# A change to a kernel

A Trainium2 kernel in Tile. Each change is traced through the code before it is run; then its result is given, and at the end why.

## The inputs

From the reference program:

~~~python
D_MODEL = 1024
BATCH = 1
SEQ = 256
DEPTH = 2
HEAD_DIM = 64
D_RNN = D_MODEL // 2
H_RNN = D_RNN // HEAD_DIM
RNN_BLOCK = D_RNN // H_RNN
CONV_W = 4
RG_C = 8.0
H_FOX = (D_MODEL // 2) // HEAD_DIM
FOX_W = H_FOX * HEAD_DIM
H_SB = D_MODEL // HEAD_DIM
SB_W = H_SB * HEAD_DIM
D_FF = 11 * D_MODEL // 4
Q_BLOCK = 128
RMS_EPS = 1e-6
N_EVEN = (DEPTH + 1) // 2
N_ODD = DEPTH // 2
HY_IN = 2 * D_RNN + 3 * FOX_W + H_FOX
HY_MIX = D_RNN + FOX_W
GRID_W = 64
CTX_LEN = 256
A_HEADS = 8
A_KV_HEADS = 2
A_WINDOW = 128
A_BLOCK = 128
B_HEADS = 8
NA_ROWS = 8
NA_COLS = 16
QA_W = A_HEADS * HEAD_DIM
KVA_W = A_KV_HEADS * HEAD_DIM
QKVB_W = B_HEADS * HEAD_DIM
EVEN_SPLITS = (QA_W, QA_W + KVA_W, QA_W + 2 * KVA_W, QA_W + 2 * KVA_W + QKVB_W, QA_W + 2 * KVA_W + 2 * QKVB_W)
EVEN_IN = QA_W + 2 * KVA_W + 3 * QKVB_W
EVEN_OUT = (A_HEADS + B_HEADS) * HEAD_DIM
C_HEADS = 16
C_Q_RANK = 384
C_KV_RANK = 256
C_NOPE = 64
C_ROPE = 32
C_V = 64
C_IN = C_Q_RANK + C_KV_RANK + C_ROPE
def setup_inputs(seed=0):
    out = dict(first_inputs(seed))
    for name, value in second_inputs(seed + 1).items():
        if name != "x":
            out[name + "_2"] = value
    return out
def setup_inputs(seed=0):
    import zlib
    import numpy as np
    out = dict(_drawn_inputs(seed))
    spreads = {}
    factors = {'rg_conv_b': 2.921,
     'rg_gate_b': 8.0,
     'fox_qk_norm': 4.707,
     'norm_mix_2': 8.0,
     'a_q_norm_2': 8.0,
     'a_k_norm_2': 8.0,
     'a_sink_2': 8.0,
     'b_q_norm_2': 8.0,
     'b_k_norm_2': 8.0,
     'b_rpb_2': 8.0,
     'o_qa_norm_2': 8.0,
     'o_kva_norm_2': 7.807,
     'o_qn_nope_2': 8.0,
     'o_qn_rope_2': 8.0,
     'o_kn_nope_2': 8.0,
     'o_kn_rope_2': 8.0}
    for name, (base, spread) in spreads.items():
        noise = np.random.default_rng([zlib.crc32(name.encode()), seed]).standard_normal(out[name].shape)
        drawn = base * np.exp(spread * noise) if base else spread * noise
        out[name] = jnp.asarray(drawn.astype(out[name].dtype))
    for name, factor in factors.items():
        out[name] = (out[name] * factor).astype(out[name].dtype)
    return out
~~~

## The kernel

This version passes the check below. Parts that the changes do not touch are left out, as marked.

~~~python
from contextlib import ExitStack, nullcontext
import numpy as np
import concourse.bass as bass
import concourse.tile as tile
from concourse import mybir
F32 = mybir.dt.float32
F32R = mybir.dt.float32r
I32 = mybir.dt.int32
AF = mybir.ActivationFunctionType
ALU = mybir.AluOpType
AX = mybir.AxisListType
PSUM = bass.MemoryType.PSUM
P = 128
D = 1024
T = 256
FF = 2816
UNIT = 1024
# ... lines 18 to 22 left out
def _pack_a(w, blocks, groups):
    v = w.reshape(-1, P, w.shape[1])
    parts = []
    for n0, nw in blocks:
        k0 = 0
# ... lines 28 to 37 left out
    for _, nw in blocks:
# ... lines 39 to 83 left out
def _const_table():
    cols, at = [], {}
    def put(name, a):
        at[name] = sum(x.shape[1] for x in cols), a.shape[1]
# ... lines 88 to 99 left out
    for t in range(2):
        pos = t * P + p
        row, col = pos // 64, pos % 64
        for nm, hd in (("a", 32), ("m", 16)):
# ... lines 104 to 112 left out
def _small_tables(i):
# ... lines 114 to 122 left out
    def row(name, a):
        a = np.asarray(a, np.float32).reshape(1, -1)
        _ROWS[name] = sum(x.shape[1] for x in rows), a.shape[1]
        rows.append(a)
# ... lines 127 to 152 left out
    c0 = np.clip(c - 8, 0, 48)
# ... lines 154 to 208 left out
class _Kernel:
    def __init__(self, ctx, tc, aps, stages=None, dump=None):
        self.ctx, self.tc, self.nc, self.aps = ctx, tc, tc.nc, aps
# ... lines 212 to 218 left out
    def pool(self, stack, name, bufs=1, **kw):
        return stack.enter_context(self.tc.tile_pool(name=name, bufs=bufs, reuse_waits="tile", **kw))
# ... lines 221 to 226 left out
    def row(self, name):
        o, n = _ROWS[name]
        return self.rows[:, o : o + n]
    def bank(self, tag="mm"):
        return self.ps.tile([P, 512], F32, tag=tag, name=f"{self.phase}_{tag}", bufs=2 if tag == "tr" else 6)
    def evac(self, dst, src):
        self.flip ^= 1
        if self.flip:
            self.nc.scalar.copy(dst, src)
        else:
            self.nc.vector.tensor_copy(dst, src)
    def split(self, hi, lo, src):
        self.last_hi = self.nc.scalar.copy(hi, src)
        self.last_lo = self.nc.vector.tensor_tensor(lo, src, hi.bitcast(F32), ALU.subtract)
    def rsqrt(self, ss, n, scale, eps):
        v = self.sm.tile([P, 16], F32, tag="rs_v", name="rs_v")[:, :n]
        self.nc.vector.tensor_scalar(v, ss, scale, eps, ALU.mult, ALU.add)
        return self.rsqrt_of(v, n)
    def rsqrt_of(self, v, n):
# ... lines 246 to 255 left out
        for _ in range(1 if self.logs else 3):
# ... lines 257 to 260 left out
    def use_logs(self):
        self.logs = True
        with self.tc.issue_after(self.silu.ins) if self.silu is not None else nullcontext():
            self.nc.scalar.preload_act_table_set("natural_log_exp_and_others")
    def bcast_row(self, src, tag="bc", pool=None, bufs=1):
        t = (pool or self.bc).tile([P, D], F32, tag=tag, name=tag, bufs=bufs)
        self.nc.gpsimd.dma_start(t[:], src.broadcast_to([P, D]))
        return t
    def weights(self, stack, name, raws, slots, ahead, stages):
        self.raws, self.slots, self.ahead = raws, slots, ahead
# ... lines 271 to 277 stand in the diff
            name, off, kc, n = self.plan[k]
            raw = self.wp.tile([P, UNIT], F32, tag=f"raw{k % self.raws}", name="raw")
            self.nc.sync.dma_start(raw[:, : kc * n], self.aps[name][:, off : off + kc * n])
            self.raw.append(raw)
    def splits(self, upto):
        while len(self.units) < min(len(self.plan), self.freed + self.slots, upto):
            self.loads()
            k = len(self.units)
            _, _, kc, n = self.plan[k]
# ... lines 287 to 293 stand in the diff
        assert self.plan[self.taken] == (name, off, kc, n), (self.plan[self.taken], (name, off, kc, n))
        self.taken += 1
        self.splits(self.taken + self.ahead)
        return tuple(x.rearrange("p (k n) -> p k n", k=kc) for x in self.units[self.taken - 1])
    def free(self, units):
        self.freed += units
    def mm3(self, out, s, m, first, last):
# ... lines 301 to 303 left out
        self.last_mm = nc.tensor.matmul(out, s[0], m[1], start=False, stop=last)
    def mms(self, out, x, t, k0, w, first, last):
# ... lines 306 to 308 left out
        for kc in range(n):
            s = [h[:, k0 + kc, t * P : (t + 1) * P] for h in x]
            self.mm3(out, s, [h[:, kc, :] for h in w], first and kc == 0, last and kc == n - 1)
    def lin_a(self, name, off, blocks, groups, x, toks, consume, head=0, tail=0, each=None):
        for bi, (_, nw) in enumerate(blocks):
            tt = list(toks(bi) if callable(toks) else toks)
            ps = {t: self.bank() for t in tt}
            units, k0 = [], 0
            for g in groups:
                units.append((off, k0, g))
                off += g * nw
                k0 += g
            nu = len(units)
            lead = head if bi == 0 else 0
            cut = nu - tail if bi == len(blocks) - 1 else nu
            runs = [units[:lead]] if lead else []
            runs += [[u] for u in units[lead:cut]]
            if cut < nu:
                runs.append(units[max(cut, lead) :])
            for run in runs:
                w = [self.wload(name, o, g, nw) for o, _, g in run]
                if each:
                    each(bi, self.last_lo)
                with ExitStack() as order:
                    for t in tt:
                        for (_, k, g), ww in zip(run, w):
                            self.mms(ps[t][:, :nw], x, t, k, ww, k == 0, k + g == k0)
                        if t == tt[-1]:
                            self.free(len(run))
                        if run[-1] is units[-1]:
                            consume(bi, t, ps[t])
                        if len(run) > 1:
                            order.enter_context(self.tc.issue_after(self.last_mm.ins))
        return off
    def lin_k(self, name, x, consume):
        ps = [[self.bank() for _ in range(2)] for _ in range(2)]
# ... lines 345 to 353 left out
    def unit_b(self, name, u, x, nt):
        w = [self.wload(name, (2 * u + i) * UNIT, 4, 256) for i in range(2)]
        if nt == 256:
            b = self.bank()
            outs = [b[:, :256], b[:, 256:]]
        else:
            outs = [self.bank()[:, :], self.bank()[:, :]]
        for c in range(2):
            for kc in range(8):
                s = [h[:, kc % 4, c * P : (c + 1) * P] for h in w[kc // 4]]
                self.mm3(outs[c], s, [h[:, kc, :nt] for h in x], kc == 0, kc == 7)
                if c and kc % 4 == 3:
                    self.free(1)
        return b if nt == 256 else outs
    def head_b(self, name, pairs, x, tiles=2):
        ws = [[self.wload(name, (4 * u + k) * UNIT, 4, 256) for k in range(4)] for u in range(pairs)]
        for t in range(tiles):
            for u in range(pairs):
                b = self.bank()
# ... lines 373 to 376 left out
                    self.free(4)
                yield t, u, b
    def norms(self, xs, mods, dst):
        with ExitStack() as st:
            pool = self.nrm or self.pool(st, "nrm")
# ... lines 382 to 395 stand in the diff
            c = slice(512 * i, 512 * i + 512)
            ins = nc.vector.scalar_tensor_tensor(y[:, c], xt[:, c], r, gain[:, c], ALU.mult, ALU.mult)
# ... lines 398 to 403 stand in the diff
            b = self.bank("tr")
            for j in range(n):
                self.nc.tensor.transpose(b[:, j * P : (j + 1) * P], y[:, (h + j) * P : (h + j + 1) * P], self.cst("ident"))
            src = b[:, : n * P].rearrange("p (k n) -> p k n", k=n)
            self.split(dst[0][:, h : h + n, c0 : c0 + P], dst[1][:, h : h + n, c0 : c0 + P], src)
    def act_pair(self, pool, chunks, nt, tag):
        return [pool.tile([P, chunks, nt], F32R, tag=f"{tag}{s}", name=f"{tag}{s}") for s in "hl"]
    def head_rstd(self, src, nh, hd, mult=1.0):
        sq = self.wk.tile([P, 512], F32, tag="sq", name="sq")
        self.nc.scalar.activation(sq[:, : nh * hd], src, AF.Square)
        ss = self.sm.tile([P, 16], F32, tag="hss", name="hss")
        self.nc.vector.tensor_reduce(
            ss[:, :nh], sq[:, : nh * hd].rearrange("p (h d) -> p h d", h=nh), AX.X, ALU.add
        )
        f = 1.0 / (mult * mult)
        return self.rsqrt(ss[:, :nh], nh, f / hd, EPS * f)
    def scale_heads(self, dst, src, r, nh, hd):
        self.nc.vector.tensor_tensor(
            dst, src.rearrange("p (h d) -> p h d", h=nh), r.unsqueeze(2).to_broadcast([P, nh, hd]), ALU.mult
        )
    def softmax(self, srcs, n, masks=None, scale=1.0, sink=None):
        nc, g = self.nc, len(srcs)
        m = self.sm.tile([P, 4], F32, tag="sm_m", name="sm_m")[:, :g]
        z = self.sm.tile([P, 4], F32, tag="sm_z", name="sm_z")[:, :g]
        p = self.at.tile([P, 2, self.pn], F32, tag="p", name="p", bufs=self.pbufs)
        if masks is not None:
            s = p
            for i in range(g):
                nc.vector.tensor_tensor_reduce(
                    s[:, i, :n], srcs[i], masks[i], 1.0, -3e38, ALU.add, ALU.max, accum_out=m[:, i : i + 1]
                )
            srcs = [s[:, i, :n] for i in range(g)]
        else:
            for i in range(g):
                nc.vector.tensor_reduce(m[:, i : i + 1], srcs[i], AX.X, ALU.max)
        if sink is not None:
            nc.vector.tensor_tensor(m, m, sink.to_broadcast([P, g]), ALU.max)
        nm = self.sm.tile([P, 4], F32, tag="sm_n", name="sm_n")[:, :g]
        nc.vector.tensor_scalar(nm, m, -scale, None, ALU.mult)
        for i in range(g):
            nc.scalar.activation(
                p[:, i, :n], srcs[i], AF.Exp, bias=nm[:, i : i + 1], scale=scale, accum_out=z[:, i : i + 1]
            )
        if sink is not None:
            e = self.sm.tile([P, 4], F32, tag="sm_e", name="sm_e")[:, :g]
            nc.vector.tensor_tensor(e, nm, sink.to_broadcast([P, g]), ALU.add)
            nc.scalar.activation(e, e, AF.Exp)
            nc.vector.tensor_tensor(z, z, e, ALU.add)
        r = self.sm.tile([P, 4], F32, tag="sm_r", name="sm_r")[:, :g]
        nc.vector.reciprocal(r, z)
        for i in range(g):
            nc.vector.tensor_scalar(p[:, i, :n], p[:, i, :n], r[:, i : i + 1], None, ALU.mult)
        return p
    def p_t(self, dst, src, nk, qt, act=False):
        b = self.bank("tr")
        for j in range(nk):
            self.nc.tensor.transpose(b[:, j * P : (j + 1) * P], src[:, j * P : (j + 1) * P], self.cst("ident"))
        evac = self.nc.scalar.copy if act else self.evac
        evac(dst[:, :nk, qt * P : (qt + 1) * P], b[:, : nk * P].rearrange("p (k n) -> p k n", k=nk))
    def pv(self, dst, chunk, c0, v, pts, causal=False):
        nk = pts[0].shape[1]
        b = self.bank()
        for kt in range(nk):
            q0 = P * kt if causal else 0
            for h in range(2):
                self.nc.tensor.matmul(
                    b[64 * h : 64 * h + 64, q0:256], v(h, kt), pts[h][:, kt, q0:], start=kt == 0, stop=kt == nk - 1
                )
        self.split(dst[0][:, chunk, c0 : c0 + 256], dst[1][:, chunk, c0 : c0 + 256], b[:, :256])
    def filler(self, ins=None, n=1):
        if ins is None:
            for _ in self.fill:
                pass
        else:
# ... lines 478 to 489 stand in the diff
                self.fill = self.adaln(self.pool(st, f"ad{l}{j}"), part)
            g = self.act_pair(big, 22, T, "g")
            head = 2
            for t, u, ps in self.head_b(f"fin{l}{j}", head, h):
                s = fw.tile([P, 512], F32, tag="s", name="s")
                nc.scalar.activation(s[:, :256], ps[:, :256], AF.Silu)
                nc.vector.tensor_tensor(s[:, 256:], ps[:, 256:], s[:, :256], ALU.mult)
                b = self.bank("tr")
                for k in range(2):
                    nc.tensor.transpose(b[:, k * P : (k + 1) * P], s[:, 256 + k * P : 256 + (k + 1) * P], self.cst("ident"))
                d = [x[:, 2 * u : 2 * u + 2, t * P : (t + 1) * P] for x in g]
                self.split(d[0], d[1], b[:, :256].rearrange("p (k n) -> p k n", k=2))
            for u in range(head, 11):
                a = self.unit_b(f"fin{l}{j}", 2 * u, h, T)
                b = self.unit_b(f"fin{l}{j}", 2 * u + 1, h, T)
                s = fw.tile([P, 512], F32, tag="s", name="s")
                self.silu = nc.scalar.activation(s[:], a[:], AF.Silu)
                ins = nc.vector.tensor_tensor(s[:], b[:], s[:], ALU.mult)
# ... lines 508 to 515 stand in the diff
            self.lin_a(f"fout{l}{j}", 0, _halves(D), G22, g, range(2), consume, tail=4, each=lambda bi, ins: bi or self.filler(ins))
            self.filler()
    def add_x(self, xs):
        def consume(bi, t, ps):
            v = xs[t][:, 512 * bi : 512 * bi + 512]
            self.nc.vector.tensor_tensor(v, ps[:], v, ALU.add)
        return consume
    def add_gated(self, xs, gates):
        def consume(bi, t, ps):
            c = slice(512 * bi, 512 * bi + 512)
            v = self.wk.tile([P, 512], F32, tag="sq", name="sq")
            self.nc.vector.tensor_tensor(v[:], ps[:], gates[t // 2][:, c], ALU.mult)
            self.nc.vector.tensor_tensor(xs[t][:, c], xs[t][:, c], v[:], ALU.add)
        return consume
    def hybrid(self):
        nc = self.nc
        with ExitStack() as st:
            big = self.pool(st, "hy")
            st2 = st.enter_context(ExitStack())
            rg = self.pool(st2, "hyrg")
            self.pn, self.pbufs = T, 2
            gain = self.bcast_row(self.aps["rows1"][4:5, :])
# ... lines 538 to 540 left out
            nc.gpsimd.dma_start(gw[:], self.aps["gatew"].rearrange("p (a b c) -> p a b c", a=2, b=4))
# ... lines 542 to 544 left out
            at = self.at = self.pool(st, "hyat", 2)
            gq = rg.tile([P, 1], F32, name="gq")
            nc.vector.tensor_tensor(gq[:], self.col("foxq"), self.cst("eighth")[:, :1], ALU.mult)
            def heads(g, t, ps):
                rs = self.head_rstd(ps[:], 8, 64)
                tok = at.tile([P, 8, 66], F32, tag="tok", name="tok")
                self.scale_heads(tok[:, :, :64], ps[:], rs, 8, 64)
                c = ct[:, t, 4 * g : 4 * g + 4].unsqueeze(2)
                nc.vector.tensor_copy(tok[:, :4, 64:65], c)
                nc.vector.tensor_scalar(tok[:, 4:, 65:66], c, -1.0, None, ALU.mult)
                nc.gpsimd.memset(tok[:, :4, 65:66], 1.0)
                nc.gpsimd.memset(tok[:, 4:, 64:65], 1.0)
                for k in range(2):
                    b = self.bank("tr")
                    for j in range(4):
                        nc.tensor.transpose(b[:66, j * P : (j + 1) * P], tok[:, 4 * k + j, :], self.cst("ident"))
                    dst = tt[k][:, 4 * g : 4 * g + 4, t * P : (t + 1) * P]
                    src = b[:66, :].rearrange("p (k n) -> p k n", k=4)
                    if k:
                        nc.scalar.activation(dst, src, AF.Copy, scale=self.col("foxk")[:66])
                    else:
                        nc.vector.tensor_scalar(dst, src, gq[:66], None, ALU.mult)
# ... lines 567 to 681 left out
    def stick(self):
        nc = self.nc
        with ExitStack() as st:
# ... lines 685 to 701 left out
            def weights(b, nh, n):
# ... lines 703 to 705 left out
                be = self.at.tile([P, 516], F32, tag="be", name="be")
                al = self.at.tile([P, 512], F32, tag="al", name="al")
                pr = self.at.tile([P, 512], F32, tag="pr", name="pr")
# ... lines 709 to 712 left out
                pv = pr[:].rearrange("p (k n) -> p k n", k=nh)
# ... lines 714 to 719 left out
            for g in range(2):
                self.lin_a(
# ... lines 722 to 728 left out
                    head=0 if g else 4,
# ... lines 730 to 744 left out
                for kk in range(0, 4, 2):
# ... lines 746 to 754 left out
                    for k in range(kk, kk + 2):
                        hd = 8 * g + 2 * k
# ... lines 757 to 765 left out
    def adaln(self, ad, part):
        nc, l = self.nc, part // 2
        js = range(24 * (part % 2), 24 * (part % 2) + 24)
        nconds = 2 if js[0] < 16 or l == 0 else 1
        s = ad.tile([P, nconds, D], F32, name="ad_s")
        nc.gpsimd.dma_start(s[:], self.aps["cond"][:nconds].unsqueeze(0).broadcast_to([P, nconds, D]))
        step = 2 if nconds == 2 else 1
        raws = []
        def load():
            k = len(raws)
            if step * k < len(js):
                raws.append(ad.tile([P, step, D], F32, tag="raw", name="ad_raw", bufs=2))
                off = (js[0] + step * k) * D
                src = self.aps[f"ada{l}"][:, off : off + step * D]
# ... lines 780 to 785 left out
        for i, j in enumerate(js):
            nc_j = 2 if l == 0 or j < 16 else 1
            for c in range(nc_j):
                raw = raws[i // step][:, i % step, :]
                junk = raw if c == nc_j - 1 else ad.tile([P, D], F32, tag="junk", name="ad_junk")[:]
                nc.vector.tensor_tensor_reduce(
                    junk,
                    raw,
# ... lines 794 to 798 left out
                    accum_out=self.modc[l][c][:, j : j + 1],
# ... lines 800 to 803 left out
        if part % 2:
            for c in range(2):
                n = 48 if l == 0 or c == 0 else 16
                b = self.bank("tr")
                nc.tensor.transpose(b[:n, :P], self.modc[l][c][:, :n], self.cst("ident"))
                rows = ad.tile([48, P], F32, tag="adb", name="adb")
                nc.gpsimd.dma_start(rows[:n], self.aps[f"adab{l}"].rearrange("o (a b) -> (o a) b", b=P)[:n])
                nc.vector.tensor_tensor(rows[:n], b[:n, :P], rows[:n], ALU.add)
                nc.gpsimd.dma_start(self.mod[l][c : c + 1, : n * P].rearrange("o (a b) -> (o a) b", b=P), rows[:n])
            yield
    def mod_rows(self, pool, l, c, which, nrm, tag=None):
# ... lines 815 to 821 stand in the diff
        return g, sh
    def gate_row(self, l, c, which, pool=None, tag=None):
        return self.bcast_row(self.mod[l][c : c + 1, D * which : D * which + D], tag or f"g{c}", pool)
    def context(self, part):
        if part == 0:
            self.c = [self.br.tile([P, D], F32, tag=f"c{t}", name=f"c{t}") for t in range(2)]
            for t in range(2):
                self.nc.gpsimd.dma_start(self.c[t][:], self.aps["ctx"][t * P : (t + 1) * P, :])
            self.rows_c = self.mod_rows(self.br, 0, 1, 0, 0, "")
        else:
            self.hc = self.act_pair(self.hp, 8, T, "h")
            for t in range(2):
                self.norm(self.nrm, self.c[t], self.rows_c[0], self.hc, t * P, self.rows_c[1])
            self.rows_x = self.mod_rows(self.br, 0, 0, 0, 0, "")
    def rope_tab(self, nm, row, hd):
        nc = self.nc
        out = []
        g = self.row(row)
        q = hd // 4
        gs = g.rearrange("p (a b c) -> p a b c", a=2, b=2)
        for t in range(2):
            c = self.xp.tile([P, hd], F32, name=f"rc{row}{t}")
            s = self.xp.tile([P, 2, 2, q], F32, name=f"rs{row}{t}")
# ... lines 845 to 848 left out
            out.append((c, s))
        return out
    def rope(self, dst, y, tab, nh, hd):
        nc = self.nc
        c, s = tab
        q = hd // 4
        tmp = self.w2.tile([P, 512], F32, tag="rtmp", name="rtmp")[:, : nh * hd]
# ... lines 856 to 864 left out
        nc.vector.tensor_tensor(dst, y, c[:].unsqueeze(1).to_broadcast([P, nh, hd]), ALU.mult)
        nc.vector.tensor_tensor(dst, dst, tmp.rearrange("p (h d) -> p h d", h=nh), ALU.add)
    def tables(self, pool):
        self.xp = pool
        n = self.aps["srow"].shape[1]
        self.rows = pool.tile([P, n], F32, name="rows")
        self.nc.gpsimd.dma_start(self.rows[:], self.aps["srow"].broadcast_to([P, n]))
        n = _CONST.shape[1] - _NC1
        self.const2 = pool.tile([P, n], F32, name="const2")
        self.nc.gpsimd.dma_start(self.const2[:], self.aps["const"][:, _NC1:])
    def even(self):
        nc = self.nc
        xs = self.x + self.c
        with ExitStack() as st:
# ... lines 879 to 883 left out
            qa = big.tile([P, 4, 2 * T], F32, name="qa")
            qb = big.tile([P, 4, 2 * T], F32, name="qb")
            kb = big.tile([P, 4, 2 * T], F32, name="kb")
            ka = big.tile([P, 2, 2 * T], F32, name="ka")
            va = big.tile([P, 4, P], F32, name="va")
            vb = big.tile([P, 4, 512], F32, name="vb")
            rq = self.rope_tab("a", "aq", 64)
            rk = self.rope_tab("a", "ak", 64)
            s2 = st.enter_context(ExitStack())
            self.w2 = self.pool(s2, "evw", 2)
            def spread(dst, y, n, t, g):
                b = self.bank("tr")
                for k in range(n):
                    nc.tensor.transpose(b[:, k * P : (k + 1) * P], y[:, k * P : (k + 1) * P], self.cst("ident"))
                d = dst[:, :n, t * P : (t + 1) * P]
# ... lines 899 to 903 left out
            def consume(bi, t, ps):
                if bi == 4:
                    self.evac(vb[:, t, :], ps[:])
                    return
                if bi == 1:
                    self.evac(va[:, t, :], ps[:, P : 2 * P])
# ... lines 910 to 917 left out
                    spread(ka, y[:].rearrange("p a b c -> p (a b c)"), 2, t, None if t < 2 else "ak")
# ... lines 919 to 923 left out
                if bi == 0 and t < 2:
                    z = self.w2.tile([P, 8, 64], F32, tag="tz", name="tz")
                    self.rope(z[:], y[:], rq[t], 8, 64)
                    y, g = z, None
                spread({0: qa, 2: qb, 3: kb}[bi], y[:].rearrange("p h d -> p (h d)"), 4, t, g)
# ... lines 929 to 935 stand in the diff
            bias = [self.br.tile([P, 2, 512], F32, tag=f"c{k}", name="bias") for k in range(2)]
# ... lines 937 to 990 stand in the diff
        xs = self.x + (self.c if l == 0 else [])
        nt, per = P * len(xs), 8 if l == 0 else 16
        with ExitStack() as st:
            def rest():
                return self.pool(st, f"ml{l}", 2), self.pool(st, f"mw{l}", 2), self.pool(st, f"mg{l}")
            if l == 0:
                big, fw, self.bc = rest()
            h = self.act_pair(self.pool(st, f"mh{l}"), 8, nt, "h")
            self.norms(xs, lambda p, c: self.mod_rows(p, l, c, 3, 2 + l), h)
            if l:
                big, fw, self.bc = rest()
            gates = [self.gate_row(l, c, 5) for c in range(len(xs) // 2)]
            if l == 0 and self.modc is not None:
                self.fill = self.adaln(self.pool(st, "ad3"), 3)
            for q in range(32 // per):
                g = self.act_pair(big, per, nt, "g")
                head = 0
                if q == 0:
                    head = 1
                    for t, u, ps in self.head_b(f"w1{l}", head, h, len(xs)):
# ... lines 1011 to 1013 left out
                        b = self.bank("tr")
# ... lines 1015 to 1017 left out
                        self.split(d[0], d[1], b[:].rearrange("p (k n) -> p k n", k=4))
                for u in range(2 * head, per // 2):
                    b = self.unit_b(f"w1{l}", q * per // 2 + u, h, nt)
                    self.filler(self.last_lo, 3)
                    for k, src in enumerate([b[:]] if nt == 256 else b):
# ... lines 1023 to 1026 left out
                        if nt == 256:
                            d = [x[:, 2 * u : 2 * u + 2, :] for x in g]
                            self.split(d[0], d[1], s[:].rearrange("p (k n) -> p k n", k=2))
                        else:
                            self.split(g[0][:, 2 * u + k, :], g[1][:, 2 * u + k, :], s[:])
                for e in range(per // 8):
                    gg = [x[:, 8 * e : 8 * e + 8, :] for x in g]
                    self.lin_a(
# ... lines 1035 to 1040 left out
                        self.add_gated(xs, gates),
# ... lines 1042 to 1044 left out
    def odd(self):
        nc = self.nc
        xs = self.x + self.c
        with ExitStack() as st:
# ... lines 1049 to 1052 left out
            self.bc = self.pool(st, "odg")
# ... lines 1054 to 1059 left out
            def latent(ps, n, row, dst, t):
                y = pw.tile([P, 384], F32, tag="ly", name="ly")
                ss = self.sm.tile([P, 1], F32, tag="ss", name="ss")
                nc.scalar.activation(y[:, :n], ps, AF.Square, accum_out=ss[:])
                r = self.rsqrt(ss[:], 1, 1.0 / n, EPS)
                nc.vector.scalar_tensor_tensor(y[:, :n], ps, r, self.row(row), ALU.mult, ALU.mult)
                self.to_t(y, n // P, dst, t * P)
            def c_in(bi, t, ps):
                if bi == 0:
                    latent(ps[:, :384], 384, "qa", cq, t)
# ... lines 1070 to 1075 left out
                    self.rope(kr[:, t : t + 1, :], y[:], rk[t], 1, 32)
                else:
                    nc.vector.tensor_tensor(kr[:, t, :], y[:, 0, :], self.row("kr"), ALU.mult)
            with ExitStack() as s2:
                h = self.act_pair(self.pool(s2, "odh"), 8, 2 * T, "h")
# ... lines 1081 to 1087 stand in the diff
                b = self.bank("tr")
                for k in range(4):
                    nc.tensor.transpose(b[:96, k * P : (k + 1) * P], src[:, k, :], self.cst("ident"))
                nc.scalar.activation(
                    dst[:, :, c0 : c0 + P],
# ... lines 1093 to 1096 left out
            def project(hq):
                qt = pq.tile([96, 4, T], F32, tag="qT", name="qT")
                kt = pq.tile([96, 4, 2 * T], F32, tag="kT", name="kT")
                kv = pq.tile([P, 4, 512], F32, tag="kv", name="kv")
                q = at.tile([P, 2, 384], F32, tag="q", name="q", bufs=1)
                sq = at.tile([P, 4, 256], F32, tag="osq", name="osq", bufs=1)
                self.lin_a(
                    "ukv", hq * 2 * 512, [(0, 512)], (2,), ck, range(4), lambda bi, t, ps: nc.scalar.copy(kv[:, t, :], ps[:])
                )
                kn = kv[:, :, :256]
                nc.scalar.activation(sq[:], kn, AF.Square)
                v = self.sm.tile([P, 16], F32, tag="hss", name="hss")
                nc.vector.tensor_reduce(v[:], sq[:].rearrange("p t (h d) -> p (t h) d", h=4), AX.X, ALU.add)
                r = self.rsqrt(v[:], 16, 1.0 / 64, EPS)
                tk = at.tile([P, 4, 4, 96], F32, tag="tk", name="tk", bufs=1)
# ... lines 1112 to 1119 left out
                self.lin_a(
                    "uq", hq * 3 * 384, [(0, 384)], GUQ, cq, range(2), lambda bi, t, ps: nc.scalar.copy(q[:, t, :], ps[:, :384])
                )
                s = sq[:].rearrange("p a b -> p (a b)")[:, :768].rearrange("p (t n) -> p t n", t=2)
                nc.scalar.activation(s, q[:], AF.Square)
# ... lines 1125 to 1130 left out
                tq = at.tile([P, 2, 4, 96], F32, tag="tq", name="tq", bufs=1)
                y = at.tile([P, 2, 4, 32], F32, tag="yqr", name="yqr", bufs=1)
                for o, n, dst in ((0, 64, tq[:, :, :, :64]), (4, 32, y[:])):
                    src = q[:, :, 64 * o : 64 * o + 4 * n].rearrange("p t (h d) -> p t h d", h=4)
                    nc.vector.tensor_tensor(
                        dst, src, r[:, :, o : o + 4].unsqueeze(3).to_broadcast([P, 2, 4, n]), ALU.mult
# ... lines 1137 to 1140 left out
                for t in range(4):
                    heads_t(kt, tk[:, t], t * P, "mk")
                yield
                for t in range(2):
                    heads_t(qt, tq[:, t], t * P, "mq")
                yield qt, kt, kv
            def probs(qt_, kt_, hd):
                srcs = []
                for qt in range(2):
                    b = self.bank()
                    nc.tensor.matmul(b[:], qt_[:, hd, qt * P : (qt + 1) * P], kt_[:, hd, :], start=True, stop=True)
                    srcs.append(b[:])
                return self.softmax(srcs, 512, None, 96.0**-0.5)
            pts = [None, None]
            def values(p, kv, hd):
                k = hd % 2
                pts[k] = at.tile([P, 4, T], F32, tag=f"pt{k}", name="pt", bufs=1)
                for qt in range(2):
                    self.p_t(pts[k], p[:, qt, :], 4, qt, True)
                if k:
# ... lines 1161 to 1186 stand in the diff
        nc, ctx, a = self.nc, self.ctx, self.aps
        on = lambda s: self.stages is None or s in self.stages
        self.ps = self.pool(ctx, "ps", space=PSUM)
        cp = self.pool(ctx, "cp")
        self.xp = cp
# ... lines 1192 to 1207 left out
        one = [x for x in names if x[:3] in ("ffn", "mix")]
        two = names[len(one) :]
        right = ctx.enter_context(ExitStack())
# ... lines 1211 to 1213 left out
        with ExitStack() as st:
            self.hp = self.pool(st, "hp1")
            self.bc = self.pool(st, "bc1")
            self.nrm = self.pool(st, "nrm1")
            self.weights(right, "wp1", 4, 8, 4, one)
            for self.phase in one:
                l, j = int(self.phase[3]), int(self.phase[-1])
                if self.phase == "mix0":
                    self.hybrid()
                elif self.phase == "mix1":
                    self.stick()
                elif self.phase != "ffn11" or not on("even"):
# ... lines 1226 to 1233 stand in the diff
                self.context(1)
            right.close()
            self.use_logs()
            pool = self.pool(right, "c", side="right")
            self.c = [pool.tile([P, D], F32, name=f"c{t}") for t in range(2)]
# ... lines 1239 to 1244 left out
        self.nrm = None
        for self.phase in two:
            if self.phase == "odd":
                self.odd()
            elif self.phase != "even":
# ... lines 1250 to 1258 left out
def _build(tc, aps, stages=None, dump=None):
    with ExitStack() as ctx:
        _Kernel(ctx, tc, aps, stages, dump).run()
def kernel(**inputs):
# ... lines 1263 to 1266 left out
    aps, arrays = {}, {}
    for name, v in a.items():
        arrays[f"in_{name}_dram"] = v
        aps[name] = nc.dram_tensor(
            f"in_{name}_dram", v.shape, mybir.dt.from_np(v.dtype), kind="ExternalInput"
        ).ap()
    aps["out"] = nc.dram_tensor("out_0_dram", (T, D), F32, kind="ExternalOutput").ap()
    with tile.TileContext(nc, schedule_with_timeline_sim=True) as tc:
        _build(tc, aps)
    r = _run(nc, [arrays], core_ids=[0])
    return np.asarray(r.results[0]["out_0_dram"]).reshape(1, T, D)
~~~

## The check

Each version is built for the chip and then run in the instruction-level simulator with its race detector on. The run must end, and the outputs must be finite and agree with the reference within bounds. A version can fail by a data race, a semaphore race, a deadlock, NaN or inf, wrong values, a read of memory that it has not written, or a refusal by the build. The simulator fills memory that was never written with NaN and refuses most reads of bytes that still belong to an earlier tile. Tile gives a tile its slot at its first write; tiles of one tag take their slots in the order in which the code first writes them, while other ready work may be reordered; a deadlock over slots is found when the kernel is built. The race detector takes semaphore waits and drains, with what follows from them, as order. Queue order serves between TensorE's matmuls and transposes, except in the row-tile case below; on another engine it does not order a compute instruction's write after an earlier compute instruction's read, whatever the distance. It also counts as data races, when nothing orders them, two engines on one PSUM bank and 32-partition quadrant, reads included; two matmuls from different row tiles of one tiling mode into one bank and quadrant; and two Pool instructions in which different Q7 cores both read or both write the same 16 partitions, the cores being counted from each operand's start partition. A wait on an engine's compute instruction covers its earlier compute instructions. Most reads of SBUF or PSUM bytes last written under another tensor's name are refused, padding included.

## Change 1, to the kernel above

~~~diff
--- before.py
+++ after.py
@@ -271,7 +271,7 @@
         self.wp = self.pool(stack, name, side="right")
         self.plan = [u for x in stages for u in _stage_units(x)]
         self.taken = self.freed = 0
-        self.raw, self.units = [], []
+        self.raw, self.units, self.guard = [], [], ()
     def loads(self):
         while len(self.raw) < min(len(self.plan), len(self.units) + self.raws):
             k = len(self.raw)
@@ -287,7 +287,10 @@
             hi, lo = [
                 self.wp.tile([P, UNIT], F32R, tag=f"{x}{k % self.slots}", name=x)[:, : kc * n] for x in ("hi", "lo")
             ]
-            self.split(hi, lo, self.raw[k][:, : kc * n])
+            with ExitStack() as order:
+                for ins in self.guard:
+                    order.enter_context(self.tc.issue_after(ins.ins))
+                self.split(hi, lo, self.raw[k][:, : kc * n])
             self.units.append((hi, lo))
         self.loads()
     def wload(self, name, off, kc, n):
@@ -382,14 +385,15 @@
             if callable(mods):
                 mods = [mods(pool, c) for c in range(len(xs) // 2)]
             for t, xt in enumerate(xs):
-                self.norm(pool, xt, mods[t // 2][0], dst, t * P, mods[t // 2][1])
+                sq, y = self.norm(pool, xt, mods[t // 2][0], dst, t * P, mods[t // 2][1])
+                self.guard = (sq if t < 2 else self.guard[0], y if t == 0 else self.guard[1])
     def norm(self, pool, xt, gain, dst, c0, shift=None):
         nc = self.nc
         y = pool.tile([P, D], F32, tag="y", name="y", bufs=2)
         ss = self.sm.tile([P, 2], F32, tag="ss", name="ss")
         for i in range(2):
             c = slice(512 * i, 512 * i + 512)
-            nc.scalar.activation(y[:, c], xt[:, c], AF.Square, accum_out=ss[:, i : i + 1])
+            sq = nc.scalar.activation(y[:, c], xt[:, c], AF.Square, accum_out=ss[:, i : i + 1])
         nc.vector.tensor_tensor(ss[:, :1], ss[:, :1], ss[:, 1:], ALU.add)
         r = self.rsqrt(ss[:, :1], 1, 1.0 / D, EPS)
         for i in range(2):
@@ -398,6 +402,7 @@
             if shift is not None:
                 ins = nc.vector.tensor_tensor(y[:, c], y[:, c], shift[:, c], ALU.add)
         self.to_t(y, 8, dst, c0)
+        return sq, ins
     def to_t(self, y, chunks, dst, c0):
         for h in range(0, chunks, 4):
             n = min(4, chunks - h)
@@ -478,12 +483,14 @@
             with self.tc.issue_after(ins.ins):
                 for _ in range(n):
                     next(self.fill, None)
-    def ffn(self, l, j, part=None, after=None):
+    def ffn(self, l, j, part=None, context=False):
         nc = self.nc
         with ExitStack() as st:
             gain = self.bcast_row(self.aps["rows1"][2 * l + j : 2 * l + j + 1, :])
             h = self.act_pair(self.hp, 8, T, "h")
             self.norms(self.x, [(gain, None)], h)
+            if context:
+                self.context(0)
             big = self.pool(st, f"ffn{l}{j}")
             fw = self.pool(st, f"ffw{l}{j}", 2)
             if self.modc is not None and part is not None:
@@ -508,8 +515,8 @@
                 d = [x[:, 2 * u : 2 * u + 2, :] for x in g]
                 self.split(d[0], d[1], s[:].rearrange("p (k n) -> p k n", k=2))
                 self.filler(ins, 2)
-            if after:
-                after()
+            if context:
+                self.context(1)
             def consume(bi, t, ps):
                 xs = self.x[t][:, 512 * bi : 512 * bi + 512]
                 nc.vector.scalar_tensor_tensor(xs, ps[:], 0.5, xs, ALU.mult, ALU.add)
@@ -815,7 +822,7 @@
         nc = self.nc
         m = self.mod[l][c : c + 1]
         tag = c if tag is None else tag
-        g = self.bcast_row(self.aps["rows2"][nrm : nrm + 1, :], f"g{tag}", pool)
+        g = self.bcast_row(self.aps["rows2"][nrm : nrm + 1, :], "bc" if tag == "" else f"g{tag}", self.bc if tag == "" else pool)
         sh = self.bcast_row(m[:, D * which : D * which + D], f"sh{tag}", pool)
         sc = self.bcast_row(m[:, D * (which + 1) : D * (which + 2)], "y", self.nrm or pool, 2)
         nc.vector.scalar_tensor_tensor(g[:], sc[:], 1.0, g[:], ALU.add, ALU.mult)
@@ -929,7 +936,7 @@
             self.lin_a("ein", 0, EVEN_BLOCKS, G8, h, (2, 3, 0, 1), consume, head=2)
             s2.close()
             self.at = self.pool(st, "evat", 2)
-            self.pn, self.pbufs = 512, 2
+            self.pn, self.pbufs = 512, 4
             oc = self.act_pair(self.hp, 8, T, "h")
             ox = self.act_pair(big, 8, T, "h")
             win = [self.cst(f"win{t}") for t in range(2)]
@@ -937,54 +944,53 @@
             bias = [bias[k // 2][:, k % 2, :] for k in range(4)]
             for k in range(4):
                 nc.vector.memset(bias[k][:, T:], 0.0)
-            def head(q, kk, hd, base, masks, sink, qs, keys):
-                r = slice(base, base + 64)
-                n = keys.stop - keys.start
-                pt = self.at.tile([P, 4, T], F32, tag=f"pt{hd % 2}", name="pt")
+            def probs(lat, glob, hd):
+                pr, r = hd // 2, slice(64 * (hd % 2), 64 * (hd % 2) + 64)
+                q, kk = (qa[:, pr], ka[:, pr // 2]) if glob else (qb[:, pr], kb[:, pr])
+                qs, keys, n = (0, slice(0, 2 * T), 2 * T) if lat else (T, slice(T, 2 * T), T)
+                masks = sink = None
+                if glob:
+                    sink = self.row("sink")[:, hd : hd + 1]
+                    masks = win if lat else None
+                elif lat:
+                    masks = [bias[2 * (hd % 2) + qt] for qt in range(2)]
+                    for qt in range(2):
+                        nc.gpsimd.dma_start(
+                            masks[qt][:, :T], self.aps["bias"][hd * T + qt * P : hd * T + (qt + 1) * P, :]
+                        )
                 srcs = []
-                b = self.bank() if n == 256 else None
+                b = None if lat else self.bank()
                 for qt in range(2):
-                    if n == 512:
-                        b = self.bank()
-                    o = b[:, :512] if n == 512 else b[:, 256 * qt : 256 * qt + 256]
+                    b = self.bank() if lat else b
+                    o = b[:, :n] if lat else b[:, n * qt : n * qt + n]
                     nc.tensor.matmul(o, q[r, qs + qt * P : qs + (qt + 1) * P], kk[r, keys], start=True, stop=True)
                     srcs.append(o)
-                p = self.softmax(srcs, n, masks, 1.0, sink)
+                return self.softmax(srcs, n, masks, 1.0, sink), n // P
+            pts = [None, None]
+            def values(lat, glob, hd, p, nk):
+                k, pr, k0 = hd % 2, hd // 2, 0 if lat else 2
+                pts[k] = self.at.tile([P, 4, T], F32, tag=f"pt{k}", name="pt", bufs=1)[:, :nk]
                 for qt in range(2):
-                    self.p_t(pt[:, : n // P], p[:, qt, :], n // P, qt)
-                return pt[:, : n // P]
+                    self.p_t(pts[k], p[:, qt, :], nk, qt, qt == 0)
+                if k:
+                    v, o = (va, [64 * (pr // 2)] * 2) if glob else (vb, [128 * pr, 128 * pr + 64])
+                    self.pv(
+                        ox if lat else oc,
+                        pr if glob else 4 + pr,
+                        0,
+                        lambda k, kt: v[:, k0 + kt, o[k] : o[k] + 64],
+                        pts,
+                    )
+            queue = []
             for lat in (True, False):
-                qs = 0 if lat else T
-                ot = ox if lat else oc
-                keys = slice(0 if lat else T, 2 * T)
-                k0 = 0 if lat else 2
-                for pr in range(4):
-                    pts = []
-                    for k in range(2):
-                        hd = 2 * pr + k
-                        sink = self.row("sink")[:, hd : hd + 1]
-                        pts.append(
-                            head(qa[:, pr], ka[:, pr // 2], hd, 64 * k, win if lat else None, sink, qs, keys)
-                        )
-                    g = pr // 2
-                    self.pv(ot, pr, 0, lambda k, kt: va[:, k0 + kt, 64 * g : 64 * g + 64], pts)
-                for pr in range(4):
-                    pts = []
-                    for k in range(2):
-                        hd = 2 * pr + k
-                        masks = None
-                        if lat:
-                            masks = [bias[2 * k + qt] for qt in range(2)]
-                            for qt in range(2):
-                                nc.gpsimd.dma_start(
-                                    bias[2 * k + qt][:, :T],
-                                    self.aps["bias"][hd * T + qt * P : hd * T + (qt + 1) * P, :],
-                                )
-                        pts.append(head(qb[:, pr], kb[:, pr], hd, 64 * k, masks, None, qs, keys))
-                    self.pv(
-                        ot, 4 + pr, 0, lambda k, kt: vb[:, k0 + kt, 64 * (2 * pr + k) : 64 * (2 * pr + k) + 64], pts
-                    )
-            gates = [self.gate_row(0, c, 2, self.br, ("g", "sh")[c]) for c in range(2)]
+                for glob in (True, False):
+                    for hd in range(8):
+                        queue.append((lat, glob, hd) + probs(lat, glob, hd))
+                        if len(queue) > 2:
+                            values(*queue.pop(0))
+            for x in queue:
+                values(*x)
+            gates = [self.gate_row(0, 0, 2, self.bc, "bc"), self.gate_row(0, 1, 2, self.br, "sh")]
             self.lin_a("eout", 0, _halves(D), G8, [ox, oc], range(4), self.add_gated(xs, gates), tail=2)
     def mlp(self, l):
         nc = self.nc
@@ -1081,7 +1087,7 @@
                 self.norms(xs, lambda p, c: self.mod_rows(p, 1, c, 0, 1), h)
                 self.lin_a("oin", 0, OIN_BLOCKS, G8, h, lambda bi: range(2 if bi == 0 else 4), c_in, head=2)
             at = self.at = self.pool(st, "odat", 2)
-            self.pn, self.pbufs = 512, 4
+            self.pn, self.pbufs = 512, 3
             ot = self.act_pair(self.pool(st, "odo"), 8, T, "o")
             gates = [self.gate_row(1, 0, 2)]
             def heads_t(dst, src, c0, g):
@@ -1161,26 +1167,28 @@
                     o = 256 + 64 * (hd % 4 - 1)
                     self.pv(ot, hd // 2, 0, lambda k, kt: kv[:, kt, o + 64 * k : o + 64 * k + 64], pts)
             new = project(0)
-            for _ in range(3):
-                next(new)
-            cur, last = next(new), None
+            steps = [new, project(1)]
+            for k in (0,0,1,1,0,0):
+                cur = next(steps[k])
+            last = None
             for hq in range(4):
                 qt_, kt_, kv = cur
-                new = project(hq + 1) if hq < 3 else iter(())
-                p0 = probs(qt_, kt_, 0)
-                if last:
-                    values(*last)
-                next(new, None)
-                p1 = probs(qt_, kt_, 1)
-                next(new, None)
-                values(p0, kv, 4 * hq)
-                p2 = probs(qt_, kt_, 2)
-                next(new, None)
-                values(p1, kv, 4 * hq + 1)
-                p3 = probs(qt_, kt_, 3)
-                cur = next(new, None)
-                values(p2, kv, 4 * hq + 2)
-                last = p3, kv, 4 * hq + 3
+                if hq:
+                    steps.append(project(hq + 1) if hq < 3 else iter(()))
+                new = steps[hq + 1]
+                ps = {}
+                for tok in ("p0 vl p1 v0 p2 v1 s p3 s v2" if hq == 0 else "p0 vl s p1 s v0 p2 v1 s p3 s v2").split():
+                    if tok == "s":
+                        r = next(new, None)
+                        cur = r or cur
+                    elif tok[0] == "p":
+                        ps[int(tok[1])] = probs(qt_, kt_, int(tok[1]))
+                    elif tok == "vl":
+                        if last:
+                            values(*last)
+                    else:
+                        values(ps[int(tok[1])], kv, 4 * hq + int(tok[1]))
+                last = ps[3], kv, 4 * hq + 3
             values(*last)
             self.lin_k("oout", ot, self.add_gated(self.x, gates))
     def run(self):
@@ -1226,8 +1234,7 @@
                     self.ffn(l, j, 2 * l + j)
                 else:
                     self.br = self.pool(st, "br")
-                    self.context(0)
-                    self.ffn(l, j, None, lambda: self.context(1))
+                    self.ffn(l, j, None, True)
             if on("even") and not on("ffn11"):
                 self.br = self.pool(st, "br")
                 self.context(0)
~~~

### Trace

1. Hunks in order.
 - `weights`: adds the field `self.guard`, empty at the start.
 - `splits`: puts `self.split` under `issue_after` for each guard instruction. Tags `hi*`, `lo*` and `raw*` are unchanged.
 - `norms`/`norm`: `norm` returns its last Square and last vector instruction, and `norms` stores them.
 - `ffn`: `context(0)` now runs after the norms, and `context(1)` keeps its place.
 - `mod_rows`: for tag `""` the gain goes to `self.bc` tag `bc` instead of `br` tag `g`.
 - `even`: `pbufs` goes from 2 to 4. `head` becomes `probs`/`values` with a queue, `pt*` gets `bufs=1`, and gate 0 moves to `bc`.
 - `odd`: `pbufs` goes from 4 to 3, project(0) and project(1) are interleaved, and a token list orders the work.
 - `run`: passes `True` instead of the lambda.

2. Names in the guard. Does `norm` always define `sq` and `ins`? `sq` is set in `for i in range(2)`, and `ins = nc.vector.scalar_tensor_tensor(...)` is set in the second loop and possibly overwritten by the shift add. In `norms`, t=0 gives (sq0, y0), so `self.guard[0]` is not read while the guard is empty. At t=1 it is (sq1, y0). At t=2 and t=3 of a four-tile input both stay. The direct `self.norm` calls in `context` ignore the return value.

3. Can the guard edge close a cycle? The edge makes `hi` on ScalarE follow sq1 and `lo` on VectorE follow y0. Both guard instructions are traced before the splits that name them. sq1 needs its x tile, its `ss` and a `y` slot (two of them, freed by earlier readers). x comes from matmuls of the preceding phase, whose units were split earlier in the code under an older guard. Nothing sq1 or y0 needs is traced later, so the edge points only backward. The edge carries no synchronisation, and `split` keeps its data dependencies on `raw`, `hi` and the old readers of the slots. `weights` resets the guard for the second pool. Only timing changes here.

4. `context(0)` after the norms, and tag `bc` with one slot. First writes in `bc`: the `gain` of ffn11, `g` of `rows_c`, `g` of `rows_x`, then gate 0 of `even`. Could `gain` be needed after `rows_c` takes the slot? Its readers are the `scalar_tensor_tensor` instructions inside `self.norms(self.x, [(gain, None)], h)`, all traced before `context(0)`. `rows_c[0]` is read by the two norms of `context(1)`, and `rows_x` is made only after that loop. Between them `ffn` has no other `bcast_row`, and `part` is None, so there is no adaln. `sc` takes tag `y` after the norms' two y tiles, whose transposes do not depend on it. The slot chain therefore runs forward.

5. Who reads `rows_x[0]`? The use is in left-out lines of `even` before `lin_a("ein", ...)`. Gate 0 is written after the attention loop, in `gates = [self.gate_row(0, 0, 2, self.bc, "bc"), ...]`, so its write waits on those reads. Gate 1 takes `sh` in `br`, where the shift row was. Two gates in two different slots are right for `gates[t // 2]`. The tag `g` in `br` has no remaining user in the printed lines. `self.mod[0]` rows are written in DRAM by an earlier phase's adaln, so moving the read later cannot lose that order.

6. `even` space. `p` is 2·512·4 = 4096 bytes; two more add 8192. `pt0` and `pt1` are 4·256·4 = 4096 bytes each and went from two slots each to one, which takes off 8192. The pool does not grow, and `br` loses a 4096-byte row.

7. `even` queue by hand. Trip 1: probs(True, True, 0), queue 1. Trip 2: queue 2. Trip 3: p2 is written, queue 3, then values of head 0. Trip 4: p3, then values of head 1 and `pv`. At a fourth first write, at most two tiles are still queued, so four slots suffice. Last trips: head 7 of (False, False) is appended, one is popped, then the two left are drained by `for x in queue`. That makes 32 values in order, each odd one paired with the even one before it in the same (lat, glob), so both `pts` have the same `nk`.

8. `even` indices. For a lat head n=512 and there are two banks, each filled by `b[:, :n]`; for context n=256 and one bank holds columns 0:256 and 256:512. The second matmul's `start` clears only written-bits, and nothing accumulates on the first half. Both matmuls of a head use the same partitions `r`, so one row tile feeds a bank. Heads of the other parity take another bank tile. Values: glob gives `va` at 64·(pr//2), and local gives `vb` at 128·pr + 64·k, the same as 64·(2·pr+k). The lambda is consumed inside `pv`, so late binding does no harm. `k0` is 0 or 2 and `nk` 4 or 2, which covers chunks 0..3 or 2..3.

9. `even` bias tiles. Head hd writes `bias[2*(hd%2)+qt][:, :T]` by DMA, while head hd−2's `tensor_tensor_reduce` read it earlier. That read does not wait on the values of its own head, and the write after read is a tracked forward dependency. Columns T: are zero from the memset and never rewritten. `pt0` with one slot: values of head 2 wait for `pv` of heads 0 and 1, traced before. `p_t` sends the qt=0 half through ScalarE, which may read PSUM and write SBUF.

10. `odd` prologue. The old code took four `next` calls, the fourth returning `qt, kt, kv`; two yields are printed and two are in left-out lines. The order (0,0,1,1,0,0) runs project(0) twice, project(1) twice, then project(0) to its end, so `cur` is project(0)'s tuple. Weight order is ukv0, uq0, ukv1, uq1, as before, so the plan assertion sees the same sequence. By hq=1 `steps` has index 2 appended, and index 3 and 4 follow.

11. `tk` and `tq` have `bufs=1`: does project(1)'s write of `tk` come before project(0)'s `heads_t(kt, tk...)`? Yes in code order. The new `tk` waits for the release of the old one, which needs those transposes. The transposes need the old `tk`, a `tr` bank and a `kT` slot. Printed lines of project(1)'s first two steps take `mm` banks through `lin_a` and no `tr` bank, and `kT` of project(0) is first written before that of project(1). So the transposes do not depend on the blocked write, and ready work may pass it. The weight splits and uq matmuls of project(1) do not read `tk` either. The same holds for `tq` and `heads_t(qt, ...)`. The wait costs time, and no cycle appears.

12. `odd` tokens. hq=0 has two `s`, which finish project(1); hq=1 and hq=2 have four each, and the fourth sets `cur`. At hq=3 the iterator is empty, and `r or cur` keeps the old tuple, unused afterward. `kv` of project(0) is last read at `vl` in hq=1, before the first `s` of project(2). `p` tiles: p0 with the last p3 pending, then p1 after `vl`, p2 after v0, p3 after v1. At most two are live, and three slots are enough. Values pairs stay (0,1) and (2,3).

13. Weighing. No fault was followed to a failure. The riskiest new access is project(1)'s write of the single-slot `tk` ahead of the readers of project(0)'s tile; it is closed by `heads_t(kt, tk[:, t], t * P, "mk")` needing nothing from the blocked write. The remaining doubt lies in the left-out yields and in slot waits there, where a deadlock would be the first failure. The forecast is a pass.

Verdict before the run: it passes the check (chance of passing: 83 in 100).

### Result

The version passed the check.

## Why change 1 passed

A near version deadlocked:

~~~text
DeadlockException: Deadlock detected!
Tile bc_8596 (needed by I-8597, InstDMACopy from kernel.py::267) is waiting for a slot of tag 'bc' (without tag= or offset=, a tile's tag is its name) of pool 'bc1' (bufs=1); all of that tag's slots are held by bc_8589.
Tile raw_8684 (needed by I-8685, InstDMACopy from kernel.py::280) is waiting for a slot of tag 'raw3' of pool 'wp1' (bufs=1); all of that tag's slots are held by raw_8508.
Tile raw_8690 (needed by I-8691, InstDMACopy from kernel.py::280) is waiting for a slot of tag 'raw0' of pool 'wp1' (bufs=1); all of that tag's slots are held by raw_8514.
[cut]
~~~

From that version to this one (the hunks that bear on the fault; 3 others are left out):

~~~diff
--- before.py
+++ after.py
@@ -490,4 +490,6 @@
             h = self.act_pair(self.hp, 8, T, "h")
             self.norms(self.x, [(gain, None)], h)
+            if context:
+                self.context(0)
             big = self.pool(st, f"ffn{l}{j}")
             fw = self.pool(st, f"ffw{l}{j}", 2)
@@ -514,6 +516,6 @@
                 self.split(d[0], d[1], s[:].rearrange("p (k n) -> p k n", k=2))
                 self.filler(ins, 2)
-            if after:
-                after()
+            if context:
+                self.context(1)
             def consume(bi, t, ps):
                 xs = self.x[t][:, 512 * bi : 512 * bi + 512]
@@ -1231,6 +1235,5 @@
                 else:
                     self.br = self.pool(st, "br")
-                    self.context(0)
-                    self.ffn(l, j, None, lambda: self.context(1))
+                    self.ffn(l, j, None, True)
             if on("even") and not on("ffn11"):
                 self.br = self.pool(st, "br")
~~~

The tight place is tag `bc` of pool `bc1`, which has one slot, because `mod_rows` now puts the gain of `rows_c` there. `bcast_row` gives ffn11's `gain` the same slot. In this version `ffn` writes `gain`, traces its only readers in `self.norms(self.x, [(gain, None)], h)`, and only then runs `self.context(0)`. The slot therefore passes from `gain` to `rows_c[0]`. The norms of `context(1)` free it before `rows_x` is made.

The near version called `self.context(0)` before `self.ffn(l, j, None, lambda: self.context(1))`. There `rows_c[0]` took the slot first, and its last readers stood in `context(1)`, after the `fin` loop. Code position alone does not hold them back, but those readers write `y` tiles, and tag `y` has two slots, first written in code order. They wait for the `y` tiles of ffn11's norms, which are freed only after `gain` has been read, and `gain` needs the slot. The message fits: `bc_8596` waits and `bc_8589` holds; likely the first is `gain` and the second `rows_c[0]`. The `raw3` and `raw0` waits are likely the weight stream stopped behind it.

The deciding rule is that tiles of one tag are first written in code order, given with the task; the message shows the slot held. In the kernel before change 1 the gain of `rows_c` sat in `br` under tag `g`, so this slot was not shared.

On a chip. No chip run of this version is shown, and a pass in the simulator leaves that open.

The trace in hindsight. The forecast was right. Step 4 decided it: it lists the writes of `bc` in order and places the readers of `gain` before `context(0)`, though it does not spell out the cycle the other order gives. Recounted: two more `p` tiles add 8192 bytes and the `pt` change removes 8192 (step 6); the queue holds at most two before each new `probs` (step 7); at most two `p` tiles are live in `odd` (step 12). Steps 10 and 11 rest on yields in left-out lines, and step 5 on unseen readers of `rows_x[0]`. The pass settles, for the build and simulator, the doubt over those yields and the slots of `tk` and `tq`.

To carry over. When a long-lived row is moved into a one-slot tag, list the first writes of that tag in code order, and check that each holder's last reader needs nothing that depends on a later tile of the tag.
